# A change to a kernel

A Trainium2 kernel in Tile for eight cores. Each change is traced through the code before it is run; then its result is given, and at the end why.

## The inputs

From the reference program:

~~~python
D_MODEL = 2048
BATCH = 1
SEQ = 512
DEPTH = 1
GLA_HEADS = 4
GLA_DK = D_MODEL // 2 // GLA_HEADS
GLA_DV = D_MODEL // GLA_HEADS
GLA_GATE_RANK = 16
GLA_GATE_NORM = 16.0
GDN_HEADS = 16
GDN_DK = D_MODEL // GDN_HEADS
GDN_DV = D_MODEL // GDN_HEADS
CONV_K = 4
CHUNK = 64
N_BRANCH = 2
BRANCH_W = D_MODEL
NORM_EPS = 1e-6
LN_EPS = 1e-5
DEEPNORM_ALPHA = (2 * DEPTH) ** 0.25
DEEPNORM_BETA = (8 * DEPTH) ** -0.25
GLA_QK = GLA_HEADS * GLA_DK
GLA_V = GLA_HEADS * GLA_DV
GDN_QK = GDN_HEADS * GDN_DK
GDN_V = GDN_HEADS * GDN_DV
IN_SPLITS = (GLA_QK, GLA_QK, GLA_V, GLA_V, GLA_GATE_RANK,
             GDN_QK, GDN_QK, GDN_V, GDN_V, GDN_HEADS, GDN_HEADS,
             N_BRANCH * D_MODEL)
IN_IS_VALUE = (False, False, True, False, False,
               False, False, True, False, False, False,
               False)
IN_TOTAL = sum(IN_SPLITS)
CONV_CH = 2 * GDN_QK + GDN_V
kernel_name = "gla_gdn_gated_parallel_deepnorm_adaln"
_first_inputs = setup_float32
~~~

The reference program's inputs, by name, type and shape, before any split over the cores:

~~~text
x: bfloat16 [1, 512, 2048]
c: bfloat16 [1, 2048]
w_ada: bfloat16 [1, 2048, 6144]
b_ada: bfloat16 [1, 6144]
w_in: bfloat16 [1, 2048, 18480]
w_gk2: bfloat16 [1, 16, 1024]
b_gk2: bfloat16 [1, 1024]
conv_w: bfloat16 [1, 4, 6144]
a_log: bfloat16 [1, 16]
dt_bias: bfloat16 [1, 16]
gla_norm_w: bfloat16 [1, 512]
gdn_norm_w: bfloat16 [1, 128]
w_branch: bfloat16 [1, 2, 2048, 2048]
w_out: bfloat16 [1, 2048, 2048]
ln_g: bfloat16 [1, 2048]
ln_b: bfloat16 [1, 2048]
~~~

## The kernel

This version passes the check below.

~~~python
import math
import numpy as np
import ml_dtypes
import concourse.bass as bass
import concourse.tile as tile
from concourse import mybir
from concourse.kernels.custom_comms.mesh import tile_mesh_einops_device
BF = mybir.dt.bfloat16
F32 = mybir.dt.float32
U16 = mybir.dt.uint16
AF = mybir.ActivationFunctionType
ALU = mybir.AluOpType
GROUPS = [list(range(8))]
ALL8 = ("core_a", "core_b", "hbm")
HEAD4 = ("core_a", "core_b")
def input_shard_spec():
    return {
        "w_gk2": (None, None, HEAD4),
        "b_gk2": (None, HEAD4),
        "gla_norm_w": (None, "hbm"),
        "a_log": (None, ALL8),
        "dt_bias": (None, ALL8),
        "w_branch": (None, None, None, ALL8),
        "w_out": (None, None, ALL8),
    }
def _consts():
    s = np.arange(128)[:, None]
    t = np.arange(128)[None, :]
    cols = [np.eye(128)]
    for l in range(7):
        b = 1 << l
        cols.append(-1.0 * ((s // (2 * b) == t // (2 * b)) & (s % (2 * b) < b) & (t % (2 * b) >= b)))
    cols.append(1.0 * (t >= s))
    cols.append(1.0 * ((s < 64) & (t >= 64)))
    cols.append(1.0 * ((s // 64 == t // 64) & (s % 64 < 32) & (t % 64 >= 32)))
    cols.append(1.0 * ((s // 32 == t // 32) & (t >= s)))
    cb = np.concatenate(cols, axis=1).astype(ml_dtypes.bfloat16)
    cf = np.zeros((128, 128 + 2 + 256), np.float32)
    cf[:, 0:128] = np.eye(128)
    cf[64, 128] = 1.0
    cf[65, 129] = 1.0
    cf[64, 130:258] = 1.0
    cf[65, 258:386] = 1.0
    return cb, cf
class Ordered:
    def __init__(self, tc, eng):
        self._tc, self._eng, self.on, self._last = tc, eng, False, None
    def __getattr__(self, name):
        f = getattr(self._eng, name)
        if not self.on or not callable(f):
            return f
        def call(*args, **kw):
            one = f(*args, **kw)
            ins = getattr(one, "ins", None)
            if ins is not None:
                if self._last is not None:
                    self._tc.add_manual_dep(
                        ins, self._last,
                        mybir.DependencyInfo(mybir.DependencyClass.NoSync, mybir.DependencyReason.DATA),
                        reason="issue order",
                    )
                self._last = ins.name
            return one
        return call
    def last(self):
        return self._last
    def order(self, on):
        self.on, self._last = on, None
def issue_after(tc, one, prev):
    tc.add_manual_dep(
        one.ins, prev,
        mybir.DependencyInfo(mybir.DependencyClass.NoSync, mybir.DependencyReason.DATA),
        reason="issue order",
    )
def kernel(tc, ins, outs):
    nc = tc.nc
    out = outs[0]
    V, S, T, G, SP = Ordered(tc, nc.vector), Ordered(tc, nc.scalar), nc.tensor, nc.gpsimd, nc.sync
    pid = SP.partition_id()
    pida = S.partition_id()
    pidg = G.partition_id()
    from contextlib import ExitStack
    es = ExitStack()
    P1 = es.enter_context(tc.sbuf_pool(name="p1", bufs=1))
    PW = es.enter_context(tc.sbuf_pool(name="pw", bufs=2))
    PP = es.enter_context(tc.psum_pool(name="pp", bufs=2))
    PG = es.enter_context(tc.psum_pool(name="pg", bufs=4))
    PL = es.enter_context(tc.psum_pool(name="pl", bufs=2))
    DR = es.enter_context(tc.tile_pool(name="dr", bufs=1, space=bass.MemoryType.DRAM))
    def pproj():
        return PP.tile([128, 512], F32, tag="proj", name="proj")
    def pgd(dt=F32, shape=None):
        return PG.tile(shape or [128, 512], dt, tag="g", name="gk")
    def pla(dt=F32, shape=None):
        return PL.tile(shape or [128, 512], dt, tag="l", name="lk")
    def bt(name, tag="bft", bufs=5, shape=None):
        return PW.tile(shape or [128, 512], BF, tag=tag, bufs=bufs, name=name)
    def ft(name, tag="f32t", bufs=3, shape=None):
        return PW.tile(shape or [128, 512], F32, tag=tag, bufs=bufs, name=name)
    x = ins["x"]
    w_in = ins["w_in"]
    w_ada = ins["w_ada"]
    S.preload_act_table_set("natural_log_exp_and_others")
    cbn, cfn = _consts()
    cbd = nc.inline_tensor(cbn, name="cb_tab")
    seln = np.repeat((np.arange(8)[:, None] // 2 == np.arange(4)[None, :]) * 1.0, 128, axis=1).astype(ml_dtypes.bfloat16)
    seld = nc.inline_tensor(seln, name="sel_tab")
    cfd = nc.inline_tensor(cfn, name="cf_tab")
    cb = P1.tile([128, cbn.shape[1]], BF, name="cb")
    cf = P1.tile([128, cfn.shape[1]], F32, name="cf")
    c16 = P1.tile([16, 128], BF, name="c16")
    SP.dma_start(out=c16[:], in_=ins["c"][0, :].rearrange("(j p) -> j p", p=128))
    ident = cb[:, 0:128]
    def cblk(i):
        return cb[:, i * 128:(i + 1) * 128]
    identf = cf[:, 0:128]
    I2 = cf[64:66, 128:130]
    S.dma_start(out=cb[:, 0:128], in_=cbd[:, 0:128])
    brow = P1.tile([32, 128], BF, name="brow")
    S.dma_start(out=brow[:], in_=ins["b_ada"][0, 0:4096].rearrange("(j p) -> j p", p=128))
    wada = P1.tile([128, 2, 16, 256], BF, name="wada", tag="big_c")
    for sec in (1, 0):
        SP.dma_start(
            out=wada[:, sec],
            in_=w_ada[0, :, bass.ds(pid * 256 + sec * 2048, 256)].rearrange("(j p) c -> p j c", p=128),
        )
    xs = P1.tile([128, 4, 2048], BF, name="xs", tag="big_a")
    for i, n in ((0, 2), (2, 1), (3, 1)):
        SP.dma_start(out=xs[:, i:i + n], in_=x[0, i * 128:(i + n) * 128, :].rearrange("(a p) c -> p a c", p=128))
    rows = P1.tile([32, 128], BF, name="rows")
    G.memset(rows[:], 0.0)
    G.dma_start(out=rows[29:31], in_=ins["b_ada"][0, bass.ds(pidg * 256 + 4096, 256)].rearrange("(j p) -> j p", p=128))
    for si in range(3):
        G.dma_start(
            out=rows[si * 8:si * 8 + 8],
            in_=ins["conv_w"][0, :, bass.ds(pidg * 256 + si * 2048, 256)].rearrange("t (h c) -> t h c", h=2),
        )
    G.dma_start(out=rows[24:26], in_=ins["b_gk2"][0, :].rearrange("(h c) -> h c", h=2))
    G.dma_start(out=rows[26:28], in_=ins["gla_norm_w"][0, :].rearrange("(h c) -> h c", h=2))
    G.dma_start(out=rows[28:29], in_=ins["gdn_norm_w"][0:1, :])
    ones = P1.tile([128, 128], BF, name="ones")
    V.memset(ones[:], 1.0)
    def const_col(val, name):
        t = P1.tile([128, 1], F32, name=name)
        V.memset(t[:], val)
        return t
    eps6 = const_col(1e-6, "eps6")
    eps5 = const_col(1e-5, "eps5")
    ln16 = const_col(-math.log(16.0), "ln16")
    lnqk = const_col(-0.5 * math.log(128.0), "lnqk")
    zc = const_col(0.0, "zc")
    def sigm(e, src_ap):
        S.activation(e, src_ap, AF.Exp, scale=-1.0)
        V.tensor_scalar(e, e, 1e18, None, ALU.min)
    def silu_of(dst, src_ap, e, sb):
        sigm(e, src_ap)
        S.activation(sb, e, AF.Ln, bias=1.0)
        S.activation(sb, sb, AF.Exp, scale=-1.0)
        V.tensor_tensor(dst, src_ap, sb, ALU.mult)
    cs16 = P1.tile([16, 128], BF, name="cs16")
    ce = P1.tile([16, 128], F32, name="ce")
    silu_of(cs16[:], c16[:], ce[:], ce[:])
    pcs = pla(BF, [128, 16])
    T.transpose(pcs[:], cs16[:], ident[0:16, 0:16])
    cs = P1.tile([128, 16], BF, name="cs")
    V.tensor_copy(cs[:], pcs[:])
    pbr = pla(BF, [128, 32])
    T.transpose(pbr[:], brow[:], ident[0:32, 0:32])
    bcol = P1.tile([128, 8, 2, 2], F32, name="bcol")
    V.tensor_copy(bcol[:, :, 0], pbr[:, 0:16].rearrange("p (r i) -> p r i", i=2))
    V.tensor_scalar(bcol[:, :, 1], pbr[:, 16:32].rearrange("p (r i) -> p r i", i=2), 1.0, None, ALU.add)
    def ada_cols(wt_, secs, off, name):
        n = 2 * len(secs)
        pa = pla(F32, [128, n])
        for k, (sec, i) in enumerate([(s_, i_) for s_ in secs for i_ in range(2)]):
            for j in range(16):
                T.matmul(pa[:, k:k + 1], lhsT=wt_[:, sec, j, i * 128:(i + 1) * 128], rhs=cs[:, j:j + 1],
                         start=(j == 0), stop=(j == 15))
        asb = P1.tile([128, n], F32, name=name)
        if off is None:
            V.tensor_copy(asb[:], pa[:])
        else:
            V.tensor_tensor(asb[:], pa[:], pv[:, off:off + n], ALU.add)
        return asb
    asb = ada_cols(wada, [0, 1], None, "asb")
    ada = P1.tile([128, 8, 4], F32, name="ada")
    tile_mesh_einops_device(tc, ada[:], asb[:], repeat="R p c -> S p R c", replica_groups=GROUPS, stream="ada")
    SEC = dict(lq=0, lk=1024, lv=2048, lg=4096, lr=6144, dq=6160, dk=8208, dv=10256, dz=12304,
               db=14352, da=14368, ma=14384, mb=16432)
    RING = 5
    ring_count = [0]
    def ring(name, shape):
        t = P1.tile(shape, BF, name=name, tag="wr", bufs=RING)
        if ring_count[0] < RING:
            G.tensor_copy(t[0:1].rearrange("p a b -> p (a b)")[:, 0:1] if len(shape) == 3
                          else t[0:1].rearrange("p a b c -> p (a b c)")[:, 0:1], asb[0:1, 0:1])
        ring_count[0] += 1
        return t
    wt = {}
    def load_w(key, width, pieces=1):
        t = ring("w_" + key, [128, 16, width])
        n = 16 // pieces
        for k in range(pieces):
            SP.dma_start(
                out=t[:, k * n:(k + 1) * n],
                in_=w_in[0, k * n * 128:(k + 1) * n * 128, bass.ds(pid * width + SEC[key], width)].rearrange(
                    "(j p) c -> p j c", p=128),
            )
        wt[key] = t
    wl = ring("w_l", [128, 16, 256])
    for k in range(2):
        SP.dma_start(
            out=wl[:, 8 * k:8 * k + 8],
            in_=w_in[0, k * 1024:(k + 1) * 1024, bass.ds((pid % 2) * 1024 + (pid // 2) * 256, 256)].rearrange(
                "(j p) c -> p j c", p=128),
        )
    wsm = P1.tile([128, 16, 20], BF, name="wsm")
    G.tensor_copy(wsm[0:1, 0, 0:1], asb[0:1, 0:1])
    SP.dma_start(out=wsm[:, :, 0:16], in_=w_in[0, :, 6144:6160].rearrange("(j p) c -> p j c", p=128))
    SP.dma_start(out=wsm[:, :, 16:18],
                 in_=w_in[0, :, bass.ds(pid * 2 + 14352, 2)].rearrange("(j p) c -> p j c", p=128))
    SP.dma_start(out=wsm[:, :, 18:20],
                 in_=w_in[0, :, bass.ds(pid * 2 + 14368, 2)].rearrange("(j p) c -> p j c", p=128))
    load_w("dk", 256)
    load_w("dq", 256)
    SP.dma_start(out=cf[:], in_=cfd[:, :])
    sel8 = P1.tile([8, 128], BF, name="sel8")
    SP.dma_start(out=sel8[:], in_=seld[:, bass.ds((pid // 2) * 128, 128)])
    wg2 = P1.tile([16, 256], BF, name="wg2")
    SP.dma_start(out=wg2[:], in_=ins["w_gk2"][0])
    ald = P1.tile([128, 2, 2], BF, name="ald")
    SP.dma_start(out=ald[:, 0], in_=ins["a_log"][0:1, :].broadcast_to([128, 2]))
    SP.dma_start(out=ald[:, 1], in_=ins["dt_bias"][0:1, :].broadcast_to([128, 2]))
    load_w("dv", 256)
    SP.dma_start(out=cb[:, 128:], in_=cbd[:, 128:])
    for key in ("lv", "dz", "lg", "mb", "ma"):
        load_w(key, 256)
    wadg = ring("wadg", [128, 1, 16, 256])
    SP.dma_start(
        out=wadg[:, 0],
        in_=w_ada[0, :, bass.ds(pid * 256 + 4096, 256)].rearrange("(j p) c -> p j c", p=128),
    )
    wbr = {}
    for b in (1, 0):
        wbr[b] = ring(f"wbr{b}", [128, 16, 256])
        SP.dma_start(out=wbr[b][:], in_=ins["w_branch"][0, b].rearrange("(j p) c -> p j c", p=128))
    wo = ring("wo", [128, 16, 256])
    SP.dma_start(out=wo[:], in_=ins["w_out"][0].rearrange("(j p) c -> p j c", p=128))
    xr = P1.tile([128, 4, 256], BF, name="xr")
    SP.dma_start(out=xr[:], in_=x[0, :, bass.ds(pid * 256, 256)].rearrange("(j p) c -> p j c", p=128))
    lng = P1.tile([128, 256], BF, name="lng")
    lnb = P1.tile([128, 256], BF, name="lnb")
    for t_, nm in ((lng, "ln_g"), (lnb, "ln_b")):
        SP.dma_start(out=t_[:], in_=ins[nm][0:1, bass.ds(pid * 256, 256)].broadcast_to([128, 256]))
    xT = P1.tile([128, 16, 512], BF, name="xT", tag="xT")
    n = 0
    for i in range(4):
        for j4 in range(4):
            px = pgd(BF)
            for k in range(4):
                j = j4 * 4 + k
                T.transpose(px[:, k * 128:(k + 1) * 128], xs[:, i, j * 128:(j + 1) * 128], ident)
            dst = xT[:, j4 * 4:j4 * 4 + 4, i * 128:(i + 1) * 128]
            src = px[:].rearrange("p (k t) -> p k t", t=128)
            if n % 2 == 0:
                V.tensor_copy(dst, src)
            else:
                S.copy(dst, src)
            n += 1
    adb = P1.tile([128, 8, 2, 2], F32, name="adb")
    V.tensor_tensor(adb[:], ada[:].rearrange("p r (s i) -> p r s i", s=2), bcol[:], ALU.add)
    hT = xT
    for j in range(16):
        r, i = j // 2, j % 2
        if j % 4 != 3:
            V.tensor_scalar(hT[:, j], xT[:, j], adb[:, r, 1, i:i + 1], adb[:, r, 0, i:i + 1], ALU.mult, ALU.add)
        else:
            S.activation(hT[:, j], xT[:, j], AF.Identity, bias=adb[:, r, 0, i:i + 1], scale=adb[:, r, 1, i:i + 1])
    last_mm = [None]
    def projT(w, lo):
        ps = pproj()
        for j in range(16):
            last_mm[0] = T.matmul(ps[:], lhsT=w[:, j, lo:lo + 128], rhs=hT[:, j], start=(j == 0), stop=(j == 15))
        return ps
    qks = P1.tile([128, 2, 512], BF, name="qks", tag="ygdn")
    for hf in range(2):
        ps = projT(wl, hf * 128)
        S.copy(qks[:, hf], ps[:])
    qkd = DR.tile([8, 128, 1024], BF, name="qkd")
    tile_mesh_einops_device(tc, qkd[:], qks[:].rearrange("p a t -> p (a t)"), repeat="R p c -> S R p c",
                            replica_groups=GROUPS, stream="qk")
    qk = P1.tile([128, 2, 2, 512], BF, name="qk", tag="qk")
    for a_ in range(2):
        G.dma_start(out=qk[:, a_].rearrange("p h t -> p (h t)"),
                    in_=qkd[bass.ds((pidg // 2) * 2 + a_, 1), :, :].rearrange("o p c -> p (o c)"))
    prw = pla(BF, [128, 32])
    issue_after(tc, T.transpose(prw[:], rows[:], ident[0:32, 0:32]), last_mm[0].ins.name)
    pv = P1.tile([128, 32], F32, name="pv")
    V.tensor_copy(pv[:], prw[:])
    taps = pv[:, 0:24].rearrange("p (s t h) -> p s t h", s=3, t=4)
    act = {}
    items = [(1, "dk", 0), (1, "dk", 1), (0, "dq", 0), (0, "dq", 1), (2, "dv", 0), (2, "dv", 1)]
    cv = {}
    def conv_step(n):
        if n < 6:
            si, key, h = items[n]
            ps = projT(wt[key], h * 128)
            acc = ft("cacc", "f32t", 3)
            S.mul(acc[:], ps[:], taps[:, si, 3, h:h + 1])
        if 0 <= n - 1 < 6:
            S.activation(cv[n - 1]["sb"][:], cv[n - 1]["sb"][:], AF.Exp, scale=-1.0)
        if 0 <= n - 2 < 4:
            c = cv[n - 2]
            r = ft("rn", "f32t", 3)
            S.activation(r[:], c["pss"][:], AF.Ln, bias=eps6[:])
            rb = bt("rnb")
            S.activation(rb[:], r[:], AF.Exp, scale=-0.5, bias=(lnqk[:] if items[n - 2][1] == "dq" else zc[:]))
        if n < 6:
            accb = bt("accb", "accb", 2)
            for k in range(1, 4):
                dst = acc if k < 3 else accb
                V.scalar_tensor_tensor(dst[:, k:512], ps[:, 0:512 - k], taps[:, si, 3 - k, h:h + 1], acc[:, k:512],
                                       ALU.mult, ALU.add)
            G.tensor_copy(accb[:, 0:3], acc[:, 0:3])
            sb = bt("sgb")
            S.activation(sb[:], accb[:], AF.Exp, scale=-1.0)
        if 0 <= n - 1 < 6:
            c = cv[n - 1]
            _, key1, h1 = items[n - 1]
            y = (P1.tile([128, 512], BF, name=f"y{key1}{h1}", tag=f"yn{key1}{h1}") if key1 == "dv" else bt("y"))
            V.tensor_tensor(y[:], c["acc"][:], c["sb"][:], ALU.mult)
            c["y"] = y
        if n < 6:
            V.tensor_scalar(sb[:], sb[:], 1e18, None, ALU.min)
            S.activation(sb[:], sb[:], AF.Ln, bias=1.0)
            cv[n] = dict(acc=accb, sb=sb)
        if 0 <= n - 1 < 6:
            if key1 == "dv":
                act[key1, h1] = y
            else:
                sq = bt("sq")
                V.tensor_tensor(sq[:], y[:], y[:], ALU.mult)
                c["pss"] = pgd()
                T.matmul(c["pss"][:], lhsT=ones[:], rhs=sq[:], start=True, stop=True)
        if 0 <= n - 2 < 4:
            _, key2, h2 = items[n - 2]
            yn = P1.tile([128, 512], BF, name=f"yn{key2}{h2}", tag=f"yn{key2}{h2}")
            V.tensor_tensor(yn[:], cv[n - 2]["y"][:], rb[:], ALU.mult)
            act[key2, h2] = yn
    psm = pla(F32, [128, 4, 20])
    for c in range(4):
        for j in range(16):
            T.matmul(psm[:, c], lhsT=hT[:, j, c * 128:(c + 1) * 128], rhs=wsm[:, j, :], start=(j == 0), stop=(j == 15))
    smc = P1.tile([128, 4, 66], F32, name="smc")
    G.memset(smc[:], 0.0)
    V.tensor_copy(smc[:, :, 0:16], psm[:, :, 0:16])
    be = P1.tile([128, 4, 2], F32, name="be")
    sigm(be[:], psm[:, :, 16:18])
    S.activation(be[:], be[:], AF.Ln, bias=1.0)
    betc = smc[:, :, 32:34]
    S.activation(betc, be[:], AF.Exp, scale=-1.0)
    aldf = P1.tile([128, 2, 2], F32, name="aldf")
    V.tensor_copy(aldf[:], ald[:])
    nea = P1.tile([128, 2], F32, name="nea")
    S.activation(nea[:], aldf[:, 0], AF.Exp)
    az = P1.tile([128, 4, 2], F32, name="az")
    a1 = P1.tile([128, 4, 2], F32, name="a1")
    V.tensor_tensor(az[:], psm[:, :, 18:20], aldf[:, 1].unsqueeze(1).broadcast_to([128, 4, 2]), ALU.add)
    S.activation(a1[:], az[:], AF.Abs)
    S.activation(a1[:], a1[:], AF.Exp, scale=-1.0)
    S.activation(a1[:], a1[:], AF.Ln, bias=1.0)
    V.scalar_tensor_tensor(az[:], az[:], 0.0, a1[:], ALU.max, ALU.add)
    V.scalar_tensor_tensor(smc[:, :, 64:66], az[:], -1.0, nea[:].unsqueeze(1).broadcast_to([128, 4, 2]), ALU.mult, ALU.mult)
    prt = pla(F32, [66, 512])
    for c in range(4):
        T.transpose(prt[:, c * 128:(c + 1) * 128], smc[:, c], identf)
    lrT = P1.tile([16, 512], BF, name="lrT")
    S.copy(lrT[:], prt[0:16])
    rowt = P1.tile([66, 512], F32, name="rowt")
    cumr = rowt
    rst = P1.tile([128, 512], BF, name="rst")
    G.memset(rst[:], 1.0)
    G.memset(rst[:].rearrange("p (n c) -> p n c", c=128)[:, :, 0:1], 0.0)
    V.tensor_tensor_scan(cumr[64:66], rst[64:66], prt[64:66], 0.0, ALU.mult, ALU.add)
    pcc = pla(F32, [128, 8])
    for c in range(4):
        T.matmul(pcc[:, 2 * c:2 * c + 2], lhsT=cumr[64:66, c * 128:(c + 1) * 128], rhs=I2, start=True, stop=True)
    cols = P1.tile([128, 4, 2], F32, name="cols")
    V.tensor_copy(cols[:], pcc[:].rearrange("p (c h) -> p c h", h=2))
    cumc = cols
    V.order(True)
    S.order(True)
    for n in range(8):
        conv_step(n)
    conv_end = S.last()
    V.order(False)
    S.order(False)
    yg = P1.tile([128, 2, 512], BF, name="ygdn", tag="ygdn")
    gd = {}
    for h in range(2):
        qT, kT, vT = act["dq", h], act["dk", h], act["dv", h]
        pcb = pgd()
        T.matmul(pcb[:], lhsT=cf[64:66, 130 + h * 128:258 + h * 128], rhs=cumr[64:66, :], start=True, stop=True)
        cb3 = pcb[:].rearrange("p (c t) -> p c t", t=128)
        ecb = P1.tile([128, 512], BF, name=f"ecb{h}", tag=f"gs{h}")
        S.activation(ecb[:], pcb[:], AF.Exp)
        lastc = P1.tile([128, 4], F32, name=f"lastc{h}")
        V.tensor_copy(lastc[:], cb3[:, :, 127])
        glast = P1.tile([128, 4], F32, name=f"glast{h}")
        S.activation(glast[:], lastc[:], AF.Exp)
        dec = ft("dec", shape=[128, 4, 128])
        for c in range(4):
            V.tensor_scalar(dec[:, c], cb3[:, c], cumc[:, c, h:h + 1], 0.0, ALU.subtract, ALU.min)
        DT = bt("DT", shape=[128, 4, 128])
        S.activation(DT[:], dec[:], AF.Exp)
        ecol = P1.tile([128, 4], F32, name=f"ecol{h}")
        S.activation(ecol[:], cumc[:, :, h], AF.Exp)
        edec = P1.tile([128, 4], F32, name=f"edec{h}")
        V.tensor_tensor(edec[:], lastc[:], cumc[:, :, h], ALU.subtract)
        S.activation(edec[:], edec[:], AF.Exp)
        pq = pgd()
        pm = pgd()
        for c in range(4):
            sl = slice(c * 128, (c + 1) * 128)
            T.matmul(pq[:, sl], lhsT=kT[:, sl], rhs=qT[:, sl], start=True, stop=True)
            T.matmul(pm[:, sl], lhsT=kT[:, sl], rhs=kT[:, sl], start=True, stop=True)
        DTi = bt("DTi", shape=[128, 4, 128])
        G.tensor_tensor(DTi[:], DT[:], cblk(8).unsqueeze(1).broadcast_to([128, 4, 128]), ALU.mult)
        QKT = P1.tile([128, 4, 128], BF, name=f"QKT{h}")
        V.tensor_tensor(QKT[:], pq[:].rearrange("p (c t) -> p c t", t=128), DTi[:], ALU.mult)
        MT = P1.tile([128, 4, 128], BF, name=f"MT{h}", tag=f"MT{h}")
        for c in range(4):
            V.scalar_tensor_tensor(MT[:, c], pm[:, c * 128:(c + 1) * 128], betc[:, c, h:h + 1], DT[:, c], ALU.mult, ALU.mult)
        ptk = pgd(BF)
        ptv = pgd(BF)
        for c in range(4):
            sl = slice(c * 128, (c + 1) * 128)
            T.transpose(ptk[:, sl], kT[:, sl], ident)
            T.transpose(ptv[:, sl], vT[:, sl], ident)
        kbe = P1.tile([128, 4, 128], BF, name=f"kbe{h}", tag=f"kbe{h}")
        kde = P1.tile([128, 4, 128], BF, name=f"kde{h}")
        vb = P1.tile([128, 4, 128], BF, name=f"vb{h}")
        for c in range(4):
            sl = slice(c * 128, (c + 1) * 128)
            S.mul(kde[:, c], ptk[:, sl], edec[:, c:c + 1])
        V.tensor_tensor(kbe[:], ptk[:].rearrange("p (c t) -> p c t", t=128),
                        ecol[:].unsqueeze(2).broadcast_to([128, 4, 128]), ALU.mult)
        S.copy(vb[:], ptv[:].rearrange("p (c t) -> p c t", t=128))
        qd = P1.tile([128, 512], BF, name=f"qd{h}")
        G.tensor_tensor(qd[:], qT[:], ecb[:], ALU.mult)
        gd[h] = dict(MT=MT, QKT=QKT, kbe=kbe, kde=kde, vb=vb, qd=qd, glast=glast)
    idb = ident.unsqueeze(1).broadcast_to([128, 4, 128])
    XY = {}
    OM = {}
    for l in range(7):
        for h in range(2):
            O = PW.tile([128, 4, 128], BF, tag=f"O{h}", bufs=3, name="O")
            eng = V if l < 3 else G
            eng.tensor_tensor(O[:], gd[h]["MT"][:], cblk(1 + l).unsqueeze(1).broadcast_to([128, 4, 128]), ALU.mult)
            OM[h, l] = O
            if l == 0:
                Y = PW.tile([128, 4, 128], BF, tag=f"Y{h}", bufs=1, name="Y")
                V.tensor_tensor(Y[:], O[:], idb, ALU.add)
                pt = pgd(BF)
                for c in range(4):
                    T.transpose(pt[:, c * 128:(c + 1) * 128], Y[:, c], ident)
                X = PW.tile([128, 4, 128], BF, tag=f"X{h}", bufs=1, name="X")
                S.copy(X[:], pt[:].rearrange("p (c t) -> p c t", t=128))
                XY[h] = (X, Y)
    for l in range(1, 7):
        b = 1 << l
        lo = lambda t: t.rearrange("p (m two b) -> p m two b", two=2, b=b)[:, :, 0, :]
        hi = lambda t: t.rearrange("p (m two b) -> p m two b", two=2, b=b)[:, :, 1, :]
        for h in range(2):
            X, Y = XY[h]
            Xf, Yf = X[:].rearrange("p c t -> p (c t)"), Y[:].rearrange("p c t -> p (c t)")
            O = OM[h, l]
            pp = pgd()
            for c in range(4):
                T.matmul(pp[:, c * 128:(c + 1) * 128], lhsT=O[:, c], rhs=X[:, c], start=True, stop=True)
            Pm = PW.tile([128, 4, 128], BF, tag=f"Pm{h}", bufs=1, name="Pm")
            S.copy(Pm[:], pp[:].rearrange("p (c t) -> p c t", t=128))
            pxy = pgd()
            if l < 6:
                for c in range(4):
                    T.matmul(pxy[:, c * 64:(c + 1) * 64], lhsT=Y[:, c], rhs=lo(Pm[:, c]), start=True, stop=True)
            for c in range(4):
                T.matmul(pxy[:, 256 + c * 64:256 + (c + 1) * 64], lhsT=Pm[:, c], rhs=hi(Y[:, c]), start=True, stop=True)
            if l < 6:
                V.tensor_tensor(lo(Xf), pxy[:, 0:256].rearrange("p (m b) -> p m b", b=b), lo(Xf), ALU.add)
            V.tensor_tensor(hi(Yf), pxy[:, 256:512].rearrange("p (m b) -> p m b", b=b), hi(Yf), ALU.add)
    for h in range(2):
        D = gd[h]
        Y = XY[h][1]
        pwt = pgd()
        for c in range(4):
            T.matmul(pwt[:, c * 128:(c + 1) * 128], lhsT=D["kbe"][:, c], rhs=Y[:, c], start=True, stop=True)
        nwT = P1.tile([128, 4, 128], BF, name=f"nwT{h}", tag=f"MT{h}")
        S.mul(nwT[:], pwt[:].rearrange("p (c t) -> p c t", t=128), -1.0)
        D["nwT"], D["Y"] = nwT, Y
    po = {h: pgd() for h in range(2)}
    st = {}
    for c in range(4):
        for h in range(2):
            D = gd[h]
            sl = slice(c * 128, (c + 1) * 128)
            pr_ = pgd()
            T.matmul(pr_[:, 0:128], lhsT=D["Y"][:, c], rhs=D["vb"][:, c], start=True, stop=(c == 0))
            if c > 0:
                T.matmul(pr_[:, 0:128], lhsT=D["nwT"][:, c], rhs=st[h][:], start=False, stop=True)
            vn = PW.tile([128, 128], BF, tag=f"vn{h}", name="vn")
            V.tensor_scalar(vn[:], pr_[:, 0:128], betc[:, c, h:h + 1], None, ALU.mult)
            if c < 3:
                T.matmul(pr_[:, 128:256], lhsT=D["kde"][:, c], rhs=vn[:], start=True, stop=True)
                sn = PW.tile([128, 128], BF, tag=f"st{h}", name="st")
                if c == 0:
                    V.tensor_copy(sn[:], pr_[:, 128:256])
                else:
                    V.scalar_tensor_tensor(sn[:], st[h][:], D["glast"][:, c:c + 1], pr_[:, 128:256], ALU.mult, ALU.add)
            if c > 0:
                T.matmul(po[h][:, sl], lhsT=st[h][:], rhs=D["qd"][:, sl], start=True, stop=False)
            T.matmul(po[h][:, sl], lhsT=vn[:], rhs=D["QKT"][:, c], start=(c == 0), stop=True)
            if c < 3:
                st[h] = sn
    def inv_rms(pss, scale_ln, bias, r, rb):
        S.activation(r, pss, AF.Ln, bias=eps6[:], scale=scale_ln)
        S.activation(rb, r, AF.Exp, scale=-0.5, bias=bias)
    def gate_silu(ps, name, wcol):
        z = bt("zc", "zz", 2)
        S.copy(z[:], ps[:])
        o = P1.tile([128, 512], BF, name=name, tag=name)
        e = bt("ze", "ze", 2)
        sigm(e[:], z[:])
        S.activation(e[:], e[:], AF.Ln, bias=1.0)
        S.activation(e[:], e[:], AF.Exp, scale=-1.0)
        V.scalar_tensor_tensor(o[:], z[:], wcol, e[:], ALU.mult, ALU.mult)
        return o
    for h in range(2):
        zs = gate_silu(projT(wt["dz"], h * 128), f"zs{h}", pv[:, 28:29])
        sq = bt("sq")
        S.activation(sq[:], po[h][:], AF.Square)
        pss = pgd()
        T.matmul(pss[:], lhsT=ones[:], rhs=sq[:], start=True, stop=True)
        og = bt("og")
        V.tensor_tensor(og[:], po[h][:], zs[:], ALU.mult)
        r = ft("rn")
        rb = bt("rnb")
        inv_rms(pss[:], 1.0 / 128.0, zc[:], r[:], rb[:])
        V.tensor_tensor(yg[:, h], og[:], rb[:], ALU.mult)
    yga = P1.tile([128, 8, 1024], BF, name="yga", tag="big_a")
    tile_mesh_einops_device(tc, yga[:], yg[:].rearrange("p a t -> p (a t)"), repeat="R p c -> S p R c",
                            replica_groups=GROUPS, stream="yg")
    vv = P1.tile([128, 4, 256], BF, name="vv", tag="vv")
    for i in range(4):
        ps = pproj()
        for j in range(16):
            T.matmul(ps[:, 0:256], lhsT=hT[:, j, i * 128:(i + 1) * 128], rhs=wt["lv"][:, j, :], start=(j == 0), stop=(j == 15))
        S.copy(vv[:, i], ps[:, 0:256])
    L = {}
    for hf in range(2):
        pg = pla()
        T.matmul(pg[:], lhsT=wg2[:, hf * 128:(hf + 1) * 128], rhs=lrT[:], start=True, stop=True)
        bcol = pv[:, 24 + hf:25 + hf]
        l1 = ft("l1", "lf", 3)
        issue_after(tc, S.activation(l1[:], pg[:], AF.Abs, bias=bcol), conv_end)
        S.activation(l1[:], l1[:], AF.Exp, scale=-1.0)
        S.activation(l1[:], l1[:], AF.Ln, bias=1.0)
        m = ft("lm", "lf", 3)
        V.tensor_scalar(m[:], pg[:], bcol, 0.0, ALU.add, ALU.min)
        V.tensor_tensor(m[:], m[:], l1[:], ALU.subtract)
        cum = P1.tile([128, 512], F32, name=f"lcum{hf}", tag=f"lcum{hf}")
        V.tensor_tensor_scan(cum[:], rst[:], m[:], 0.0, ALU.mult, ALU.add)
        q, k = qk[:, 0, hf], qk[:, 1, hf]
        def unit(d, scale, src, name):
            e = bt("le", "lb", 4)
            S.activation(e[:], d, AF.Exp, scale=scale)
            o = P1.tile([128, 512], BF, name=f"{name}{hf}")
            (G if name in ("qh", "kd", "km") else V).tensor_tensor(o[:], src, e[:], ALU.mult)
            return o
        R = dict(cum=cum)
        R["qh"] = unit(cum[:], 1.0 / 16.0, q, "qh")
        c3 = cum[:].rearrange("p (n t) -> p n t", t=128)
        d = ft("ld", "lf", 3)
        V.tensor_tensor(d[:].rearrange("p (n t) -> p n t", t=128), c3[:, :, 127:128].broadcast_to([128, 4, 128]), c3, ALU.subtract)
        R["kd"] = unit(d[:], 1.0 / 16.0, k, "kd")
        gl = P1.tile([128, 4], F32, name=f"lgl{hf}")
        S.activation(gl[:], c3[:, :, 127], AF.Exp, scale=1.0 / 16.0)
        R["gl"] = gl
        for b in (64, 32):
            n = 256 // b
            c4 = cum[:].rearrange("p (n t) -> p n t", t=2 * b)
            d = ft("ld", "lf", 3)
            d4 = d[:].rearrange("p (n t) -> p n t", t=2 * b)
            ref = c4[:, :, b - 1:b].broadcast_to([128, n, b])
            V.tensor_tensor(d4[:, :, 0:b], ref, c4[:, :, 0:b], ALU.subtract)
            V.tensor_tensor(d4[:, :, b:2 * b], c4[:, :, b:2 * b], ref, ALU.subtract)
            e = bt("le", "lb", 4)
            S.activation(e[:], d[:], AF.Exp, scale=1.0 / 16.0)
            for nm, src in (("q", q), ("k", k)):
                o = P1.tile([128, 512], BF, name=f"{nm}{b}_{hf}")
                (G if nm == "k" else V).tensor_tensor(o[:], src, e[:], ALU.mult)
                R[f"{nm}{b}"] = o
        c5 = cum[:].rearrange("p (n t) -> p n t", t=32)
        d = ft("ld", "lf", 3)
        V.tensor_tensor(d[:].rearrange("p (n t) -> p n t", t=32), c5, c5[:, :, 15:16].broadcast_to([128, 16, 32]), ALU.subtract)
        R["qm"] = unit(d[:], 1.0 / 16.0, q, "qm")
        R["km"] = unit(d[:], -1.0 / 16.0, k, "km")
        L[hf] = R
    A = P1.tile([128, 4, 128], BF, name="lA", tag="yndq0")
    def attn(qn, kn):
        ps = pla()
        for c in range(4):
            sl = slice(c * 128, (c + 1) * 128)
            for hf in range(2):
                T.matmul(ps[:, sl], lhsT=L[hf][kn][:, sl], rhs=L[hf][qn][:, sl], start=(hf == 0), stop=(hf == 1))
        return ps[:].rearrange("p (c t) -> p c t", t=128)
    def bm(i):
        return cblk(i).unsqueeze(1).broadcast_to([128, 4, 128])
    p64 = attn("q64", "k64")
    V.tensor_tensor(A[:], p64, bm(9), ALU.mult)
    p32 = attn("q32", "k32")
    A2 = P1.tile([128, 4, 128], BF, name="lA2", tag="yndq1")
    V.tensor_tensor(A2[:], p32, bm(10), ALU.mult)
    V.tensor_tensor(A[:], A[:], A2[:], ALU.add)
    pmd = attn("qm", "km")
    for c in range(4):
        V.copy_predicated(A[:, c], cblk(11).bitcast(U16), pmd[:, c])
    kdt = {}
    for hf in range(2):
        pt = pla(BF)
        for c in range(4):
            sl = slice(c * 128, (c + 1) * 128)
            T.transpose(pt[:, sl], L[hf]["kd"][:, sl], ident)
        kdt[hf] = P1.tile([128, 4, 128], BF, name=f"kdt{hf}", tag=f"yndk{hf}")
        S.copy(kdt[hf][:], pt[:].rearrange("p (c t) -> p c t", t=128))
    SS = {}
    for hf in range(2):
        prev = None
        for c in range(3):
            pk = pla()
            T.matmul(pk[:, 0:256], lhsT=kdt[hf][:, c], rhs=vv[:, c], start=True, stop=True)
            s_ = P1.tile([128, 256], BF, name=f"S{hf}_{c}")
            if prev is None:
                V.tensor_copy(s_[:], pk[:, 0:256])
            else:
                V.scalar_tensor_tensor(s_[:], prev[:], L[hf]["gl"][:, c:c + 1], pk[:, 0:256], ALU.mult, ALU.add)
            SS[hf, c + 1] = s_
            prev = s_
    osb = {}
    sqs = {}
    for dv in range(2):
        ol = pla()
        for c in range(4):
            sl = slice(c * 128, (c + 1) * 128)
            if c > 0:
                for hf in range(2):
                    T.matmul(ol[:, sl], lhsT=SS[hf, c][:, dv * 128:(dv + 1) * 128], rhs=L[hf]["qh"][:, sl],
                             start=(hf == 0), stop=False)
            T.matmul(ol[:, sl], lhsT=vv[:, c, dv * 128:(dv + 1) * 128], rhs=A[:, c], start=(c == 0), stop=True)
        sq = bt("sq", "lb", 4)
        S.activation(sq[:], ol[:], AF.Square)
        sqs[dv] = sq
        osb[dv] = P1.tile([128, 512], BF, name=f"osb{dv}", tag=f"yndv{dv}")
        V.tensor_copy(osb[dv][:], ol[:])
    pssl = pla()
    for dv in range(2):
        T.matmul(pssl[0:1], lhsT=ones[:, 0:1], rhs=sqs[dv][:], start=(dv == 0), stop=(dv == 1))
    ssr = P1.tile([1, 512], BF, name="ssr", tag="lcum0")
    V.tensor_scalar(ssr[:], pssl[0:1], 1.0 / 256.0, None, ALU.mult)
    ss8 = P1.tile([8, 512], BF, name="ss8", tag="lrT")
    tile_mesh_einops_device(tc, ss8[:], ssr[:], repeat="R p c -> S (R p) c", replica_groups=GROUPS, stream="ss")
    yl = P1.tile([128, 4, 2, 128], BF, name="ygla", tag="ygla")
    og = {}
    for dv in range(2):
        gs = gate_silu(projT(wt["lg"], dv * 128), f"gs{dv}", pv[:, 26 + dv:27 + dv])
        og[dv] = bt("og", "lb", 4)
        V.tensor_tensor(og[dv][:], osb[dv][:], gs[:], ALU.mult)
    psr = pla()
    T.matmul(psr[:], lhsT=sel8[:], rhs=ss8[:], start=True, stop=True)
    r = ft("rn", "lf", 3)
    rb = bt("rnb", "lb", 4)
    inv_rms(psr[:], 1.0 / 512.0, ln16[:], r[:], rb[:])
    for dv in range(2):
        V.tensor_tensor(yl[:, :, dv], og[dv][:].rearrange("p (j t) -> p j t", t=128),
                        rb[:].rearrange("p (j t) -> p j t", t=128), ALU.mult)
    yla = P1.tile([128, 4, 8, 256], BF, name="yla", tag="big_c")
    with tc.collective(replica_groups=GROUPS, shared_outs=[yla[:]], sems=4, stream="yl") as cc:
        for j in range(4):
            cc.remote_dma_broadcast_einops(yla[:, j], yl[:, j].rearrange("p i t -> p (i t)"), remote_sem=cc.sems[j],
                                           repeat="R p c -> S p R c")
        for j in range(4):
            cc.wait_inc(cc.sems[j], 16, acquire=[yla[:, j]])
    gcol = ada_cols(wadg, [0], 29, "gcol")
    pgb = pla(F32, [128, 256])
    for i in range(2):
        T.matmul(pgb[:, i * 128:(i + 1) * 128], lhsT=gcol[:, i:i + 1].broadcast_to([128, 128]), rhs=identf,
                 start=True, stop=True)
    gateb = P1.tile([128, 256], F32, name="gateb")
    V.tensor_copy(gateb[:], pgb[:])
    mg = {}
    for key in ("mb", "ma"):
        mg[key] = P1.tile([128, 2, 512], BF, name=f"mg{key}", tag={"mb": "rowt", "ma": "vv"}[key])
        for i in range(2):
            ps = projT(wt[key], i * 128)
            e = bt("me", "ze", 2)
            sigm(e[:], ps[:])
            S.activation(e[:], e[:], AF.Ln, bias=1.0)
            S.activation(mg[key][:, i], e[:], AF.Exp, scale=-1.0)
    t1 = P1.tile([128, 2, 512], F32, name="t1", tag="qk")
    for i in range(2):
        ps = pproj()
        for kk in range(16):
            T.matmul(ps[:], lhsT=wbr[1][:, kk, i * 128:(i + 1) * 128],
                     rhs=yga[:, kk // 2, (kk % 2) * 512:(kk % 2 + 1) * 512], start=(kk == 0), stop=(kk == 15))
        V.tensor_tensor(t1[:, i], ps[:], mg["mb"][:, i], ALU.mult)
    lng8 = P1.tile([128, 256], BF, name="lng8")
    V.tensor_scalar(lng8[:], lng[:], 0.125, None, ALU.mult)
    m18 = P1.tile([128, 2], F32, name="m18")
    V.memset(m18[:, 0:1], -1.0)
    V.memset(m18[:, 1:2], 8.0)
    mall = P1.tile([128, 4, 8, 256], BF, name="mall", tag="xT")
    stall = P1.tile([128, 4, 8, 2], F32, name="stall")
    fa = P1.tile([128, 4, 8, 256], BF, name="fa", tag="big_a")
    NQ = 4
    with tc.collective(replica_groups=GROUPS, shared_outs=[mall[:], stall[:], fa[:]], sems=12, stream="tail") as cc:
        sem = cc.sems
        for j in range(NQ):
            ts = slice(j * 128, (j + 1) * 128)
            ps = pproj()
            for i in range(2):
                for kk in range(16):
                    T.matmul(ps[:, i * 128:(i + 1) * 128], lhsT=wbr[0][:, kk, i * 128:(i + 1) * 128],
                             rhs=yla[:, j, kk // 2, (kk % 2) * 128:(kk % 2 + 1) * 128],
                             start=(kk == 0), stop=(kk == 15))
            t0 = PW.tile([128, 2, 128], F32, tag="t0", bufs=1, name="t0")
            V.tensor_tensor(t0[:], ps[:, 0:256].rearrange("p (i t) -> p i t", i=2), mg["ma"][:, :, ts], ALU.mult)
            mq = P1.tile([128, 2, 128], BF, name=f"mq{j}", tag=["qm0", "km0", "q64_1", "k64_1"][j])
            V.tensor_tensor(mq[:], t0[:], t1[:, :, ts], ALU.add)
            cc.remote_dma_broadcast_einops(mall[:, j], mq[:].rearrange("p i t -> p (i t)"), remote_sem=sem[j],
                                           repeat="R p c -> S p R c")
        rr = {}
        def out_cols(j):
            cc.wait_inc(sem[j], 16, acquire=[mall[:, j]])
            ps = pproj()
            for kk in range(16):
                T.matmul(ps[:, 0:256], lhsT=mall[:, j, kk // 2, (kk % 2) * 128:(kk % 2 + 1) * 128], rhs=wo[:, kk],
                         start=(kk == 0), stop=(kk == 15))
            r = P1.tile([128, 256], F32, name=f"r{j}", tag=["q64_0", "k64_0", "q32_0", "k32_0"][j])
            V.tensor_tensor(r[:], ps[:, 0:256], gateb[:], ALU.mult)
            V.scalar_tensor_tensor(r[:], xr[:, j], 2.0 ** 0.25, r[:], ALU.mult, ALU.add)
            bs = PW.tile([128, 6], F32, tag="bs", name="bs")
            V.bn_stats(bs[:], r[:])
            mv = P1.tile([128, 2], F32, name=f"mv{j}")
            V.bn_aggr(mv[:], bs[:])
            V.scalar_tensor_tensor(mv[:, 1:2], mv[:, 0:1], mv[:, 0:1], mv[:, 1:2], ALU.mult, ALU.add)
            V.tensor_tensor(mv[:], mv[:], m18[:], ALU.mult)
            cc.remote_dma_broadcast_einops(stall[:, j], mv[:], remote_sem=sem[4 + j], repeat="R p c -> S p R c")
            V.tensor_tensor(r[:], r[:], lng[:], ALU.mult)
            rr[j] = r
        def normed(j):
            cc.wait_inc(sem[4 + j], 16, acquire=[stall[:, j]])
            r = rr[j]
            tot = PW.tile([128, 2], F32, tag="tot", name="tot")
            V.tensor_reduce(tot[:], stall[:, j].rearrange("p r c -> p c r"), mybir.AxisListType.X, ALU.add)
            nv = PW.tile([128, 1], F32, tag="nv", name="nv")
            V.scalar_tensor_tensor(nv[:], tot[:, 0:1], tot[:, 0:1], tot[:, 1:2], ALU.mult, ALU.subtract)
            rs = PW.tile([128, 1], F32, tag="rs", name="rs")
            S.activation(rs[:], nv[:], AF.Ln, bias=eps5[:], scale=-1.0 / 64.0)
            S.activation(rs[:], rs[:], AF.Exp, scale=-0.5)
            V.scalar_tensor_tensor(r[:], lng8[:], tot[:, 0:1], r[:], ALU.mult, ALU.add)
            fin = P1.tile([128, 256], BF, name=f"fin{j}", tag=["qm1", "km1", "q32_1", "k32_1"][j])
            V.scalar_tensor_tensor(fin[:], r[:], rs[:], lnb[:], ALU.mult, ALU.add)
            cc.remote_dma_broadcast_einops(fa[:, j], fin[:], remote_sem=sem[8 + j], repeat="R p c -> S p R c")
            cc.wait_inc(sem[8 + j], 16, acquire=[fa[:, j]])
            SP.dma_start(out=out[0, j * 128:(j + 1) * 128, :], in_=fa[:, j].rearrange("p r c -> p (r c)"))
        out_cols(0)
        out_cols(1)
        out_cols(2)
        normed(0)
        out_cols(3)
        normed(1)
        normed(2)
        normed(3)
    es.close()
~~~

## The check

Each version is built for the chip and then run in the instruction-level simulator with its race detector on. The run must end, and the outputs must be finite and agree with the reference within bounds. A version can fail by a data race, a semaphore race, a deadlock, NaN or inf, wrong values, a read of memory that it has not written, or a refusal by the build. The simulator fills memory that was never written with NaN and refuses most reads of bytes that still belong to an earlier tile. Tile gives a tile its slot at its first write; tiles of one tag take their slots in the order in which the code first writes them, while other ready work may be reordered; a deadlock over slots is found when the kernel is built.

## Change 1, to the kernel above

~~~diff
--- before.py
+++ after.py
@@ -5,6 +5,7 @@
 import concourse.tile as tile
 from concourse import mybir
 from concourse.kernels.custom_comms.mesh import tile_mesh_einops_device
+from concourse.replica_groups import get_cc_xor_peer_info
 BF = mybir.dt.bfloat16
 F32 = mybir.dt.float32
 U16 = mybir.dt.uint16
@@ -720,9 +721,12 @@
     V.memset(m18[:, 1:2], 8.0)
     mall = P1.tile([128, 4, 8, 256], BF, name="mall", tag="xT")
     stall = P1.tile([128, 4, 8, 2], F32, name="stall")
-    fa = P1.tile([128, 4, 8, 256], BF, name="fa", tag="big_a")
+    fah = [ring(f"fa{k}", [128, 2, 8, 256]) for k in range(2)]
+    for k in range(2):
+        G.memset(fah[k][:], 0.0)
+    fa = [fah[j // 2][:, j % 2] for j in range(4)]
     NQ = 4
-    with tc.collective(replica_groups=GROUPS, shared_outs=[mall[:], stall[:], fa[:]], sems=12, stream="tail") as cc:
+    with tc.collective(replica_groups=GROUPS, shared_outs=[mall[:], stall[:], fah[0][:], fah[1][:]], sems=12, stream="tail") as cc:
         sem = cc.sems
         for j in range(NQ):
             ts = slice(j * 128, (j + 1) * 128)
@@ -738,7 +742,7 @@
             V.tensor_tensor(mq[:], t0[:], t1[:, :, ts], ALU.add)
             cc.remote_dma_broadcast_einops(mall[:, j], mq[:].rearrange("p i t -> p (i t)"), remote_sem=sem[j],
                                            repeat="R p c -> S p R c")
-        rr = {}
+        rr, fins = {}, {}
         def out_cols(j):
             cc.wait_inc(sem[j], 16, acquire=[mall[:, j]])
             ps = pproj()
@@ -770,9 +774,7 @@
             V.scalar_tensor_tensor(r[:], lng8[:], tot[:, 0:1], r[:], ALU.mult, ALU.add)
             fin = P1.tile([128, 256], BF, name=f"fin{j}", tag=["qm1", "km1", "q32_1", "k32_1"][j])
             V.scalar_tensor_tensor(fin[:], r[:], rs[:], lnb[:], ALU.mult, ALU.add)
-            cc.remote_dma_broadcast_einops(fa[:, j], fin[:], remote_sem=sem[8 + j], repeat="R p c -> S p R c")
-            cc.wait_inc(sem[8 + j], 16, acquire=[fa[:, j]])
-            SP.dma_start(out=out[0, j * 128:(j + 1) * 128, :], in_=fa[:, j].rearrange("p r c -> p (r c)"))
+            fins[j] = fin
         out_cols(0)
         out_cols(1)
         out_cols(2)
@@ -781,4 +783,15 @@
         normed(1)
         normed(2)
         normed(3)
+        for arm in tc.SwitchCoreId([mybir.EngineType.Pool]):
+            rank = arm.logical % 8
+            to = [get_cc_xor_peer_info(arm.logical - rank + q, q, node_id_4=arm.node_id_4) for q in range(8)]
+            for j in range(NQ):
+                cc.remote_dma(fa[j][:, rank], fins[j][:], remote_sem=sem[8 + j], pid=to[rank].peer_pid,
+                              routing_id=to[rank].peer_routing_id, dma_engine_mask=to[rank].peer_dma_mask)
+            if rank == 0:
+                for j in range(NQ):
+                    cc.wait_inc(sem[8 + j], sum(bin(one.peer_dma_mask).count("1") for one in to), acquire=[fa[j]])
+        for j in range(NQ):
+            SP.dma_start(out=out[0, j * 128:(j + 1) * 128, :], in_=fa[j].rearrange("p r c -> p (r c)"))
     es.close()
~~~

### Trace

1. The diff, hunk by hunk.
 - Import: adds `get_cc_xor_peer_info`.
 - Buffers: `fa` (`[128, 4, 8, 256]`, tag `big_a`) becomes two tiles `fah[0]`, `fah[1]` of `[128, 2, 8, 256]` on tag `wr` (5 slots). Both are zeroed by `G.memset`. `fa` is now a list of four views, and `shared_outs` names both tiles.
 - `rr, fins = {}, {}`.
 - `normed(j)`: the broadcast of `fin`, the wait on `sem[8 + j]` and the output DMA are removed; `fins[j] = fin` is kept.
 - End: a `SwitchCoreId` block on Pool issues four `remote_dma` per core and waits on rank 0 only. Four output DMAs on SP follow on every core.

2. Ring slots. Is there room for two more `wr` tiles? The first writes run wl 1, dk 2, dq 3, dv 4, lv 5, dz 6, lg 7, mb 8, ma 9, wadg 10, wbr1 11, wbr0 12, wo 13. The new tiles are 14 and 15. With five slots, 14 and 15 need two slots that earlier tiles have released, for instance those of ma and wadg. Each new tile is 2·8·256·2 = 8192 bytes per partition, as is `[128, 16, 256]` in BF16, so the tag does not grow.

3. Could that slot wait be circular? The last reader of ma is `projT(wt[key], i * 128)` with key `"ma"`. The last reader of wadg is `ada_cols(wadg, [0], 29, "gcol")`. Both stand above the memsets and need nothing from the tail collective. `wbr[0]` and `wo` are read inside the tail but hold slots 12 and 13, which the new tiles do not take. The memsets wait for finished work only, so no cycle appears. `ring` evaluates its `G.tensor_copy` branch only while `ring_count[0] < RING`; the count is already 13, so no 3-D or 4-D rearrange is applied.

4. Views and operands. `fah[j // 2][:, j % 2]` is `[128, 8, 256]`: j=0 gives tile 0 half 0, j=1 tile 0 half 1, j=3 tile 1 half 1. `fa[j][:, rank]` is `[128, 256]`, matching `fins[j][:]`. The output view `"p r c -> p (r c)"` is `[128, 2048]`, matching 128 rows of `out`. The memset is a GpSimd write to SBUF; no PSUM is touched. Shapes and engines close.

5. Lifetime of `fins`. The tags are qm1, km1, q32_1, k32_1, one per j, in single-slot P1. The four tiles are distinct, and no later tile takes those tags. The reads by `remote_dma` come after `normed(3)`, and each `fin` is written in full under that name first. The delayed read therefore meets intact bytes.

6. The destination of the sends. `to[q]` is built from `arm.logical - rank + q` and `q`, that is, from core q of the group at xor distance q. Taking the arguments at their names, the peer is q xor q = 0. The sends use only `to[rank]`:
 - rank 0: core 0 at distance 0, sending to core 0;
 - rank 1: core 1 at distance 1, sending to core 0;
 - rank 5: 5 xor 5 = 0;
 - rank 7: 7 xor 7 = 0.
 All eight ranks send column `fa[j][:, rank]` to core 0, and nothing is sent to cores 1 to 7. The helper's body is left out. The wait restricted to `if rank == 0` confirms this reading: only core 0 expects data.

7. Semaphore values on rank 0. For each j, core 0 waits for the sum of the bit counts of all eight masks in `to`, which are the masks the eight senders use toward core 0. Removed constant: `cc.wait_inc(sem[8 + j], 16, ...)` for eight senders, two each. If one increment arrives per engine in a mask, the wait asks for exactly what arrives. Indices 8 to 11 lie within `sems=12`, and each j has its own semaphore, so one piece's increments cannot fill another's wait. This agrees with the Trainium skill's DMA page, which says that only the full count means that all data landed, and asks for one semaphore per slot in flight.

8. Could ranks hang? Core 0 needs four sends from each rank. Each rank sends after its own `normed(3)`, which waits on `sem[4 + j]`, fed by broadcasts from every core's `out_cols`. No step before the sends depends on `sem[8..11]`. Ranks 1 to 7 never wait on those semaphores and nobody increments theirs. Core 0 issues its four sends before its waits. No cycle is visible.

9. Could a remote write meet the zeroing on core 0? `G.memset(fah[k][:], 0.0)` precedes `tc.collective(... shared_outs=[..., fah[0][:], fah[1][:]])`, the place where the tiles are handed to peers. The collective's handshake is not printed. Independently of it, the sends of data for `stall` and `mall` separate the two events: each sender must have received core 0's `stall` pieces, which come long after the memsets in the code. No overlap can be established here.

10. The output read on core 0. `SP.dma_start(out=out[0, ...], in_=fa[j]...)` comes after the block whose rank 0 arm acquires `fa[j]`. Tile tracks the acquire as an access to those bytes, so SP is ordered after the wait. How the arms are merged for tracking is not printed; it gives no positive fault.

11. The output read on cores 1 to 7. Which writer filled `fa[j]` there? By step 6, no remote DMA targets those cores, and not even the core's own `fin` is copied into its own `fa`: for rank 3, `fins[j]` goes to core 0's column 3. The only local writer is the memset. Those SP DMAs therefore read written bytes, with no NaN and no unwritten-memory refusal, and write 0.0 over all 4·128 rows by 2048 columns.

12. Does any later line repair that? After the output loop only `es.close()` runs. The old line, `remote_dma_broadcast_einops(fa[:, j], fin[:], ..., repeat="R p c -> S p R c")`, filled all eight columns on every core, and each core stored the full result. Now core 0 stores the result and seven cores store zeros. The reference is a normalised output with `ln_g` and `ln_b`, which is not zero.

13. Which cores' outputs are compared? That deciding line is left out. The check states that the outputs must agree with the reference, and the kernel declares no output sharding, so each core's `out` has the full shape. Read plainly, seven of the eight copies are wrong. The explicit memset and the rank 0 gather suggest an author who expects only core 0's copy to count; if so, steps 2 to 10 leave nothing that fails.

14. Ranking. Slots, shapes, lifetimes, counts and ordering close as far as the printed code goes. The one certain effect, on every schedule, is zero output on cores 1 to 7: finite, written, unraced, and different from the reference. It is a failure only if those copies are compared, which the stated check implies but does not spell out. The forecast is wrong values, with a substantial chance of passing if core 0's output alone is judged.

Verdict before the run: it gives wrong values (chance of passing: 45 in 100).

### Result

The version passed the check.

## Why change 1 passed

A near version read memory that it had not written, or went out of bounds:

~~~text
concourse.bass_interp.WorkerFailure: Worker process crashed during simulation: 2 (exit code 1), 3 (exit code 1), 4 (exit code 1), 5 (exit code 1), 6 (exit code 1), 7 (exit code 1), 8 (exit code 1)
Worker 2 raised RuntimeError: Attempt to read data for sbuf tensor fa_1877 (id: 276) accessed memory that's potentially conflicting with
- yga_1326 (line 551, id: 189)
(The other workers' errors are in this exception's `raised`, and on stderr.)
~~~

From that version to this one:

~~~diff
--- before.py
+++ after.py
@@ -722,7 +722,10 @@
     mall = P1.tile([128, 4, 8, 256], BF, name="mall", tag="xT")
     stall = P1.tile([128, 4, 8, 2], F32, name="stall")
-    fa = P1.tile([128, 4, 8, 256], BF, name="fa", tag="big_a")
+    fah = [ring(f"fa{k}", [128, 2, 8, 256]) for k in range(2)]
+    for k in range(2):
+        G.memset(fah[k][:], 0.0)
+    fa = [fah[j // 2][:, j % 2] for j in range(4)]
     NQ = 4
-    with tc.collective(replica_groups=GROUPS, shared_outs=[mall[:], stall[:], fa[:]], sems=12, stream="tail") as cc:
+    with tc.collective(replica_groups=GROUPS, shared_outs=[mall[:], stall[:], fah[0][:], fah[1][:]], sems=12, stream="tail") as cc:
         sem = cc.sems
         for j in range(NQ):
@@ -785,10 +788,10 @@
             to = [get_cc_xor_peer_info(arm.logical - rank + q, q, node_id_4=arm.node_id_4) for q in range(8)]
             for j in range(NQ):
-                cc.remote_dma(fa[:, j, rank], fins[j][:], remote_sem=sem[8 + j], pid=to[rank].peer_pid,
+                cc.remote_dma(fa[j][:, rank], fins[j][:], remote_sem=sem[8 + j], pid=to[rank].peer_pid,
                               routing_id=to[rank].peer_routing_id, dma_engine_mask=to[rank].peer_dma_mask)
             if rank == 0:
                 for j in range(NQ):
-                    cc.wait_inc(sem[8 + j], sum(bin(one.peer_dma_mask).count("1") for one in to), acquire=[fa[:, j]])
+                    cc.wait_inc(sem[8 + j], sum(bin(one.peer_dma_mask).count("1") for one in to), acquire=[fa[j]])
         for j in range(NQ):
-            SP.dma_start(out=out[0, j * 128:(j + 1) * 128, :], in_=fa[:, j].rearrange("p r c -> p (r c)"))
+            SP.dma_start(out=out[0, j * 128:(j + 1) * 128, :], in_=fa[j].rearrange("p r c -> p (r c)"))
     es.close()
~~~

The riskiest place is the last loop, `SP.dma_start(out=out[0, ...], in_=fa[j]...)`, which every core runs although every `to[rank]` leads to core 0. On the other seven cores the only writer of those bytes is `G.memset(fah[k][:], 0.0)`.

The near version had no memset and kept `fa` on tag `big_a`, after `xs` and `yga`. Its message prints worker 2's error, a read of `fa_1877` that potentially conflicts with `yga_1326`; workers 2 to 8 crashed and worker 1 did not, and those seven are likely ranks 1 to 7. The rule, from the message and the stated check, is that most reads must meet bytes that their own tile was the last to write. The memsets satisfy it. The move to the ring adds no bytes: tiles 14 and 15 likely take the slots of `ma` and `wadg`, whose last readers stand earlier.

On rank 0 all eight columns arrive. `wait_inc` executes nothing; it makes later reads of `fa[j]` wait. After the join, the SP reads wait for the largest count over the arms, and the join pads the other ranks up to it, so they do not hang.

The pass shows that the zeros stored by seven cores did not fail the comparison, so those copies were likely not compared.

On a chip. No chip run of this version is shown, and a pass in the simulator leaves that open.

The trace in hindsight. Step 13 went wrong: "Read plainly, seven of the eight copies are wrong." It granted that the deciding line is left out, yet leaned to every core's `out` being compared, and step 14 built its forecast of wrong values on that. The printed code pointed to a gather for one core: all sends go to core 0, only `if rank == 0` announces a count, and on rank 0 the memset is overwritten in all eight columns, so its zeros are read only on the other cores. The step noted this gather and gave it too little weight. Step 11 had the facts that decide the case.

Step 8 is false in "Ranks 1 to 7 never wait on those semaphores": their SP reads stand after the join and wait for the padded count; the padding, which "nobody increments theirs" leaves out, is what avoids a hang. It also treats the waits as queue instructions, which they are not by default.

Step 9 rests on the memsets standing earlier "in the code". Code order alone does not order a Pool memset before a peer's write. What likely ties them is the naming of `fah[0][:]` and `fah[1][:]` in `shared_outs` after the memsets; the handshake itself is not printed.

To carry over. When a broadcast becomes a gather to one core but all cores still read the buffer, check that each other core has a local write to that tile before the read, and ask separately whose output the gather is meant to serve.
